# A change to a kernel

A Trainium2 kernel in raw Bass. Each change is traced through the code before it is run; then its result is given, and at the end why.

## The inputs

From the reference program:

~~~python
D_MODEL = 1024
BATCH = 1
SEQ = 512
DEPTH = 2
HEAD_DIM = 64
D_FF = 4 * D_MODEL
RMS_EPS = 1e-6
RWKV_HEADS = 8
RWKV_WIDTH = RWKV_HEADS * HEAD_DIM
RWKV_DECAY_LORA = 64
RWKV_A_LORA = 64
RWKV_GATE_LORA = 128
RWKV_GN_EPS = 6.4e-4
RWKV_SIZES = (RWKV_WIDTH, RWKV_WIDTH, RWKV_WIDTH, RWKV_DECAY_LORA, RWKV_A_LORA, RWKV_GATE_LORA)
RWKV_COLS = sum(RWKV_SIZES)
GDN_HEADS = 8
GDN_WIDTH = GDN_HEADS * HEAD_DIM
GDN_CONV = 4
GDN_CHUNK = 64
GDN_SIZES = (3 * GDN_WIDTH, GDN_HEADS, GDN_HEADS, GDN_WIDTH)
GDN_COLS = sum(GDN_SIZES)
EVEN_COLS = RWKV_COLS + GDN_COLS
EVEN_MIX_WIDTH = RWKV_WIDTH + GDN_WIDTH
DSA_HEADS = 8
DSA_KV_HEADS = 2
DSA_GROUP = DSA_HEADS // DSA_KV_HEADS
DSA_WIDTH = DSA_HEADS * HEAD_DIM
IDX_HEADS = 8
IDX_DIM = 64
DSA_TOPK_MAX = 256
DSA_Q_BLOCK = 128
MOBA_HEADS = 8
MOBA_WIDTH = MOBA_HEADS * HEAD_DIM
MOBA_BLOCK = 256
MOBA_TOPK = 3
MOBA_Q_BLOCK = 32
ODD_COLS = sum(ODD_SIZES)
ODD_MIX_WIDTH = DSA_WIDTH + MOBA_WIDTH
~~~

The reference program's inputs, by name, type and shape:

~~~text
x: float32 [1, 512, 1024]
norm1_g: float32 [2, 1024]
norm2_g: float32 [2, 1024]
mlp_w1: float32 [2, 1024, 4096]
mlp_w2: float32 [2, 4096, 1024]
ev_w_in: float32 [1, 1024, 3856]
ev_w_out: float32 [1, 1024, 1024]
rwkv_mu: float32 [1, 1792]
rwkv_w0: float32 [1, 512]
rwkv_w2: float32 [1, 64, 512]
rwkv_a0: float32 [1, 512]
rwkv_a2: float32 [1, 64, 512]
rwkv_g2: float32 [1, 128, 512]
rwkv_k_k: float32 [1, 512]
rwkv_k_a: float32 [1, 512]
rwkv_r_k: float32 [1, 8, 64]
rwkv_lnx_w: float32 [1, 512]
rwkv_lnx_b: float32 [1, 512]
gdn_conv_w: float32 [1, 4, 1536]
gdn_a_log: float32 [1, 8]
gdn_dt_bias: float32 [1, 8]
gdn_norm_w: float32 [1, 64]
od_w_in: float32 [1, 1024, 2888]
od_w_out: float32 [1, 1024, 1024]
dsa_q_norm: float32 [1, 64]
dsa_k_norm: float32 [1, 64]
idx_k_ln_w: float32 [1, 64]
idx_k_ln_b: float32 [1, 64]
moba_q_norm: float32 [1, 64]
moba_k_norm: float32 [1, 64]
~~~

## The kernel

This version passes the check below. Parts that the changes do not touch are left out, as marked.

~~~python
from contextlib import ExitStack, contextmanager
import numpy as np
import concourse.bass as bass
from concourse import mybir
F32 = mybir.dt.float32
F32R = mybir.dt.float32r
I32 = mybir.dt.int32
ALU = mybir.AluOpType
ACT = mybir.ActivationFunctionType
AX = mybir.AxisListType
P = 128
SEQ = 512
D = 1024
DFF = 4096
HD = 64
KT = D // P
TT = SEQ // P
W = SEQ
NH = 8
PAIRS = NH // 2
# ... lines 21 to 24 left out
UW = 256
USLOT = UW + NH
LEVELS = 6
RMS_EPS = 1e-6
# ... lines 29 to 64 left out
def trunk_kernel(nc, a, out):
    ctx = ExitStack()
    with ctx:
        def sem(name):
            return ctx.enter_context(nc.semaphore(name))
        ARENA, PARTS = 53000, 28224
        X_HI, PW_HI, X_LO = 6696, 12968, 46760
        with nc.sbuf_tensor("below_x_hi", [P, X_HI], F32), nc.sbuf_tensor("x_hi", [P, KT, W], F32R) as PH, \
                nc.sbuf_tensor("below_pw", [P, PW_HI - X_HI - KT * W], F32), \
                nc.sbuf_tensor("pw_hi", [P, 3, KT, P], F32R) as PWH, nc.sbuf_tensor("pw_lo", [P, 3, KT, P], F32R) as PWL:
            pass
        lower = ctx.enter_context(nc.sbuf_tensor("lower", [P, PARTS], F32))
        with nc.sbuf_tensor("below_x_lo", [P, X_LO - PARTS], F32), nc.sbuf_tensor("x_lo", [P, KT, W], F32R) as PL:
# ... lines 78 to 82 left out
        AH, AL, HL, HH = (parts(n_, 1, KT, W)[:, 0] for n_ in ("a_hi", "a_lo", "h_lo", "h_hi"))
        WHB, WLB = (ctx.enter_context(nc.sbuf_tensor(n_, [P, 2, KT * USLOT], F32R)) for n_ in ("w_hi", "w_lo"))
        ps = ctx.enter_context(nc.psum_tensor("ps", [P, 8, 512], F32))
        bank = [ps[:, i, :] for i in range(8)]
# ... lines 87 to 99 left out
        def wide(x):
            return x.rearrange("p n w -> p (n w)")
        XT = grid(carve(KT * W), KT, W)
        o_const = carve(4 * P)
        CONST = flat(o_const, 4 * P)
        IDENT, ONES, HEADS2, INCL = (flat(o_const + i * P, P) for i in range(4))
# ... lines 106 to 123 left out
        BETA, GLOG, GTMP, GCUM = by_chunk(NH), by_chunk(NH), by_chunk(NH), by_chunk(NH)
# ... lines 125 to 128 left out
        NMEAN, VAR, RSTD, UNUSED = small(NH), small(16), small(16), small(4)
# ... lines 130 to 143 left out
        RKV, GQKV = grid(o_rkv, 12, W), grid(o_gqkv, 12, W)
# ... lines 145 to 149 left out
        XIN = grid(o_gqkv, TT, D)
        PR, PR2 = flat(o_z, P), flat(o_z + P, P)
        SQ = [None] + [grid(o_ring + 4 * W, KT, W)] * 3
# ... lines 153 to 158 left out
        RS = [flat(carve(W), W)] + [flat(o_ring + 12 * W, W)] * 3
        JUNK, DIAG, ABF = flat(o_g, D), flat(o_bon, W), flat(o_gqkv + 8 * W, W)
        SQ_KK, SQ_GQ = [SQ_KKS[:, c * W:(c + 1) * W] for c in range(4)], [Z[:, c, :] for c in range(4)]
        SQ_GK = [WA, GD, G2, LW2]
        HALVES = (slice(0, HD), slice(HD, P))
# ... lines 164 to 192 left out
        RAW = flat(o_ht, 2 * KT * USLOT).rearrange("p (s k n) -> p s k n", s=2, k=KT)
# ... lines 194 to 200 left out
        o_bias = PARTS
        BIASW = P * TT * (TT + 1) // 2
        BIAS = grid(o_bias, 2, BIASW)
        o_att = o_bias + 2 * BIASW
        SQ1, SQK = [grid(o_att, 4, W), grid(o_att + 4 * W, 4, W)], grid(o_att + 9 * W, 2, W)
        RT = grid(o_att, 4, W)
        o_wh1, o_wl1 = PARTS + 4 * KT * W + KT * USLOT, PARTS + 4 * KT * W + 3 * KT * USLOT
        PT = [[grid(o_att, TT, W), grid(o_att + TT * W, TT, W)], [grid(o_wh1, TT, W), grid(o_wl1, TT, W)]]
        assert o_att + (2 * TT + 3) * W <= PARTS + 2 * KT * W
        ZB = [grid(o, 2, W) for o in (o_att + 2 * TT * W, o_ring + 16 * W, o_ring + 18 * W, o_score,
                                      o_score + 2 * W)]
        assert o_score + 4 * W <= PARTS
        NZ = len(ZB)
        PV = [L1[:, 20, :], flat(o_att + (2 * TT + 2) * W, W)]
        RB = DIST
        RSW = [flat(o_score + 4 * W + i * P, P) for i in range(3)]
        assert o_score + 4 * W + 3 * P <= PARTS
        OUTT = grid(work, TT, D)
        at = dict(norm1=0, norm2=16, mu=32, w0=46, a0=50, k_k=54, k_a=58, r_k=62, lnx_w=66,
# ... lines 220 to 222 left out
        def pc(name, i):
            return PC[:, at[name] + i:at[name] + i + 1]
# ... lines 225 to 228 left out
        bank_filled, bank_read = sem("bank_filled"), sem("bank_read")
# ... lines 230 to 244 left out
              for c in range(4)]
        tiles += [("GV0", 0, GDN_QKV + 1024, P)] + [("GV1", c, GDN_QKV + 1152 + c * P, P) for c in range(3)]
        tiles += [("Z", c, GDN_Z + c * P, P) for c in range(4)]
# ... lines 248 to 254 stand in the diff
        q_fin = 287
        VIW = P + NH
        u_out, u_mlp = [0, 48], [4, 52]
        u_ikv, u_iq, u_kv, u_dq, u_mq, u_mk, u_mv = 36, 37, 39, 40, 42, 44, [46, 47]
        (dma_gain, dma_par, dma_late, dma_out, ident, consts, squares, rms, h_ready, topk_rounds,
         pads_zero, lora_shifted, lora_act, conv_out, conv_used, kk_ready, sq_grp, rs_grp, bonus_in, gate_in, gate_ln,
         glog_ready, gcum_ready, l0_dve, l0_act, mix_ready, h1_ready, h_hi, h_lo, mix_hi, mix_lo, hi_ready,
         lo_ready, h1_sq, h1_hi, sq_sum, p_filled, pw_hi, pw_lo, p_hi, p_lo, token_sq, diag_ready) = (sem(n) for n in (
             "dma_gain dma_par dma_late dma_out ident consts squares rms h_ready topk_rounds "
             "pads_zero lora_shifted lora_act conv_out conv_used kk_ready sq_grp rs_grp bonus_in gate_in gate_ln "
             "glog_ready gcum_ready l0_dve l0_act mix_ready h1_ready h_hi h_lo mix_hi mix_lo hi_ready "
             "lo_ready h1_sq h1_hi sq_sum p_filled pw_hi pw_lo p_hi p_lo token_sq diag_ready").split())
        dma_x, p_read = [sem("dma_x0"), sem("dma_x1")], [sem("p_read_dve"), sem("p_read_act")]
        pr_full = [sem("pr_full0"), sem("pr_full1")]
        raw_full = [sem("raw_full0"), sem("raw_full1")]
# ... lines 270 to 278 left out
             "r_kk r_lt r_rbm r_kd r_mkv r_x1 r_ks r_u r_y r_rs e_state e_og e_oc "
             "e_sqg e_sqr e_var e_ln e_rstd e_on r_tr r_tg").split())
# ... lines 281 to 290 stand in the diff
        LAG = 2
        VALUES, SUMS = 7, 6
        def slope(b, p):
            return float(np.float32(2.0) ** np.float32(-0.5 * (2 * (b % PAIRS * 2 + p) + b // PAIRS + 1)))
# ... lines 295 to 301 stand in the diff
        ev, od = a["ev_w_in"][0], a["od_w_in"][0]
        def raw_count(u):
            return 16 * (u // 2 + 1) + (48 if u >= (u_ikv, u_kv)[u % 2] else 0)
        def unit_cols(u):
            return USLOT if u == u_ikv else UW
        def as_f32(x):
# ... lines 308 to 318 stand in the diff
        @block.sync
        def _(sp):
            def rows(dst, vec):
                sp.dma_start(dst, vec).then_inc(dma_par, 16)
# ... lines 323 to 398 left out
            for i in (1, 3):
                sp.wait_ge(fin_dve, i // 2 + 1)
                sp.dma_start(out[0, i * P:(i + 1) * P, 512:D], OUTT[:, i, 512:D]).then_inc(dma_out, 16)
            sp.wait_ge(dma_out, 16 * 2 * TT)
        @block.tensor
        def _(pe):
            def take(q, dyn=0):
                if q >= 8:
                    pe.wait_ge(bank_read, dyn + (q - 7))
                return bank[q % 8]
# ... lines 409 to 422 stand in the diff
                    if waits is not None:
                        waits[0](k)
                    pe.matmul(o, wh, xh, start=(i_ == 0), stop=False)
                    pe.matmul(o, wl, xh, start=False, stop=False)
                for i_, (k, wh, wl, xh, xl) in enumerate(pairs):
                    if waits is not None:
                        waits[1](k)
                    mm = pe.matmul(o, wh, xl, start=False, stop=(i_ == n_ - 1))
                return mm
# ... lines 432 to 441 left out
            def first_tiles():
# ... lines 443 to 449 left out
                for u in range(2):
                    for k in range(KT):
                        pe.wait_ge(p_read[0], p_reads(pq["x"] + k))
                        mm = pe.matmul(o[u], PWH[:, u, k, :], PL[:, k, :], start=False, stop=(k == KT - 1))
# ... lines 454 to 460 left out
            for k in range(KT):
# ... lines 462 to 464 left out
                for i in range(TT):
                    mm = pe.transpose(o[:, i * P:(i + 1) * P], XIN[:, i, k * P:(k + 1) * P], IDENT)
# ... lines 467 to 470 left out
            for i in range(TT):
                mm = pe.matmul(o[:, i * P:(i + 1) * P], ONES, DIAG[:, i * P:(i + 1) * P], start=True, stop=True)
# ... lines 473 to 481 left out
            for i in range(TT):
                mm = pe.transpose(o[:, 16 * i:16 * i + 16], ABF[0:16, i * P:(i + 1) * P], IDENT[0:16, 0:16])
# ... lines 484 to 502 left out
            for part in HALVES:
                for i, rows in enumerate(HALVES):
                    mm = pe.matmul(o[part, 64 + 32 * i:96 + 32 * i], HEADS2[:, rows], wide(GLOG),
# ... lines 506 to 527 left out
            def turn(b, src, done):
                for j in range(PAIRS):
                    mm = pe.transpose(bank[b][:, j * P:(j + 1) * P], src[:, j, :], IDENT)
# ... lines 531 to 533 left out
            def head_products(s, b, lhs, span, done):
                two = span.rearrange("p (a n) -> p a n", a=2)
                for j in range(PAIRS):
                    for k, first in ((0, 0), (1, 0), (0, 1), (1, 1)):
# ... lines 538 to 540 left out
                        mm = pe.matmul(ps[HALVES[k], b + p, j * P:(j + 1) * P].rearrange("p (a t) -> p a t", a=2),
# ... lines 542 to 632 left out
            def state_sums(s, k, reads_above=True):
# ... lines 634 to 636 left out
                def outer(b, lhs, rhs, start):
                    for j in range(PAIRS):
                        for p in range(2):
                            mm = pe.matmul(ps[HALVES[p], b, j * HD:(j + 1) * HD], lhs[part, j, p, :],
# ... lines 641 to 648 left out
            def half_added(k, b, mats, vals):
                part = HALVES[k]
                for h_ in range(NH):
                    j, q = h_ // 2, h_ % 2
                    mm = pe.matmul(ps[part, b, h_ * HD:(h_ + 1) * HD], mats[part, j, q, :], vals[part, j, q, :],
# ... lines 654 to 731 left out
            keep_busy(bank[3], 1)
# ... lines 733 to 735 left out
            pe.wait_ge(bank_read, Q0)
            pe.sem_inc(bank_filled, Q0)
            def split_unit(u, q, xh, xl, dyn_u=0, dyn_q=0, waits=None, ks=tuple(range(KT))):
                pe.wait_ge(lo_ready, dyn_u + (u + 1))
                for b in range(2):
                    cols = slice(b * P, (b + 1) * P)
# ... lines 742 to 750 stand in the diff
                    pe.wait_ge(bank_read, 48 + q_m2[1] + max(k, 3) + 1)
                    if half == 1 and b == 0:
                        pe.wait_ge(fin_act, TT)
                    for i in range(TT):
                        mm = pe.transpose(bank[(q_m2[1] + i) % 8][:, b * P:(b + 1) * P],
# ... lines 756 to 761 stand in the diff
                        split_unit(u_mlp[l] + v, q_m1[l] + 2 * v, AH, AL, i * 8, i * 16)
                    hidden = (lambda k: pe.wait_ge(h1_hi, i * 8 + (32 * l + k + 1)),
                              lambda k: pe.wait_ge(h1_ready, i * 8 + (32 * l + 4 + k + 1)))
                    for v in range(4):
                        split_unit(u_mlp[l] + 4 + v, q_m2[l] + 2 * v, HH, HL, i * 8, i * 16,
                                   hidden if v == 0 else None)
                n, u = 2 * l + 1, u_mlp[l]
# ... lines 769 to 775 stand in the diff
                        pe.matmul(o[:, :], w_low(u)[:, k, cols], AH[:, k, :], start=False, stop=False)
                pe.wait_ge(sq_sum, sums_to(n + 1))
                pe.matmul(sums[:, :], ONES, SQ[n][:, 0, :], start=True, stop=True).then_inc(bank_filled, 1)
# ... lines 779 to 801 stand in the diff
                for b in range(2):
                    cols = slice(b * P, (b + 1) * P)
                    products(take(q_m2[l] + 6 + b, 48)[:, :],
                             [(k, w_high(u)[:, k, cols], w_low(u)[:, k, cols], HH[:, k, :], HL[:, k, :])
                              for k in range(KT)]).then_inc(bank_filled, 1)
                    turned_tiles(1, range(2) if b == 0 else range(2, 4))
            def projected(l, xh, xl, waits, ks):
                for v in range(4):
                    split_unit(u_out[l] + v, q_out[l] + 2 * v, xh, xl, waits=waits if v == 0 else None, ks=ks)
# ... lines 811 to 832 stand in the diff
                products(take(q)[:, :], [(k, w_high(u)[:, k, cols], w_low(u)[:, k, cols], HH[:, k, :], HL[:, k, :])
                                         for k in range(KT)]).then_inc(bank_filled, 1)
            def mv(v):
                u = u_mv[v]
                pe.wait_ge(lo_ready, u + 1)
                for i in range(TT):
                    token_major(take(q_mv[v * TT + i])[:, 0:UW], i, w_high(u)[:, :, 0:UW],
                                w_low(u)[:, :, 0:UW])\
                        .then_inc(bank_filled, 1)
            def index_products(i):
                for hh in range(NH):
                    p, j = hh % 2, hh // 2
                    pe.matmul(take(q_idx[(i - 1) * NH + hh])[:, 0:P * (i + 1)],
                              L1[p * HD:(p + 1) * HD, 16 + j, i * P:(i + 1) * P],
                              L1[p * HD:(p + 1) * HD, 20, 0:P * (i + 1)],
# ... lines 848 to 854 stand in the diff
            pe.wait_ge(n_used, 1)
            pe.wait_ge(bank_read, q_iq[3] + 1)
# ... lines 857 to 860 left out
            def head_sums(n, q, x):
                pe.wait_ge(n_sq, n)
                for t in range(x.shape[1]):
                    pe.matmul(take(q + t)[:, :], HEADS2, x[:, t, :], start=True, stop=True)\
                        .then_inc(bank_filled, 1)
            for v in range(2):
                split_unit(u_dq + v, q_dq[2 * v], HH, HL)
# ... lines 868 to 888 left out
            def turned(n):
                i, rows, wdt = rows_of(n)
                for p in range(2):
# ... lines 892 to 894 left out
                    for s in range(i + 1):
                        mm = pe.transpose(bank[4 + p][:, s * P:(s + 1) * P],
                                          ZB[n % NZ][:, p, s * P:(s + 1) * P], IDENT)
                    mm.then_inc(at_t, 1)
            def values(b):
# ... lines 900 to 903 left out
                for s in range(TT):
                    for p in range(2):
                        mm = pe.matmul(bank[VALUES][p * HD:(p + 1) * HD, s * P:W],
# ... lines 907 to 910 left out
            def row_sums(n):
# ... lines 912 to 915 left out
                mm = pe.transpose(bank[SUMS][:, rows], RSW[n % 3], IDENT)
# ... lines 917 to 935 left out
        def _(act):
            t = Tally(act, act_step)
            def filled(q, dyn=0):
                act.wait_ge(bank_filled, dyn + (q + 1))
            def src(q):
                return bank[q % 8]
            for i, name in enumerate(("norm1_g", "norm2_g")):
                act.dma_start(PR[16 * i:16 * i + 16, :], a[name].rearrange("l (c p) -> (l c) p", p=P))\
                   .then_inc(dma_gain, 16)
            act.dma_start(XIN[:, :, 512:D], x_rows[:, :, 512:D]).then_inc(dma_x[1], 16)
            def norm(n, ready, between=lambda k: None):
# ... lines 947 to 955 stand in the diff
                act.activation(RS[n], src(q_norm[n])[:, :], ACT.Ln, bias=RMS_EPS, scale=1.0 / D)\
                   .then_inc(bank_read, 1)
                act.wait_ge(bank_read, q_norm[n] + 1)
                act.activation(RS[n], RS[n], ACT.Exp, scale=-0.5).then_inc(rms, 1)
            def weight_hi(u, dyn=0, q_done=None, dyn_q=0):
                act.wait_ge(raw_full[u % 2], dyn + raw_count(u))
                if q_done is not None:
# ... lines 963 to 972 stand in the diff
                if u >= 3:
                    act.wait_ge(p_filled, tile_q[u - 3] + 1)
                act.activation(PWH[:, u % 3, :, 0:w], PRAW[:, u % 2, :, 0:w], ACT.Copy).then_inc(pw_hi, 1)
            def inverse_norm(name, squared):
                q = pq[name]
                for c in range(4):
                    act.wait_ge(p_filled, q + c + 1)
                    act.activation(squared[c], bank[(q + c) % 8], ACT.Ln, bias=1e-6).then_inc(p_read[1], 1)
                act.wait_ge(p_read[1], p_reads(q + 3))
                for c in range(4):
                    last = act.activation(squared[c], squared[c], ACT.Exp, scale=-0.5)
# ... lines 984 to 1126 left out
            def turned_out(s):
                rows = slice(s * P, (s + 1) * P)
                act.wait_ge(f_tr, s + 1)
                for j in range(4):
                    last = act.activation(R[:, j, rows], bank[6][:, j * P:(j + 1) * P], ACT.Identity,
                                          bias=pc("lnx_b", j), scale=pc("lnx_w", j))
# ... lines 1133 to 1194 left out
            def norm_and_weights(l, n):
                def between(k):
                    if k % 2 == 1:
                        weight_hi(u_out[l] + k // 2 + 2, q_done=q_out[l] + k)
                norm(n, q_out[l], between)
            def mlp(l):
                def quarter(i, units):
                    for v in range(8):
                        if v < 4:
                            for b in (2 * v, 2 * v + 1):
                                sq = SQT[:, b % 4, :]
                                act.wait_ge(bank_read, i * 16 + (q_m1[l] + b + 1))
                                act.activation(sq, sq, ACT.Square).then_inc(h1_sq, 1)
                                act.wait_ge(h1_sq, i * 8 + (32 * l + b + 1))
                                act.activation(HH[:, b, :], sq, ACT.Copy).then_inc(h1_hi, 1)
                        if v < units:
# ... lines 1211 to 1242 stand in the diff
            for b in range(2):
                evacuate(q_iq[b], 16 + b)
            weight_hi(u_iq + 2, q_done=q_iq[1])
            def mv(v):
                for i in range(TT):
                    q = q_mv[v * TT + i]
                    filled(q)
                    act.activation(VALL[:, i, 512 + v * UW:512 + (v + 1) * UW],
                                   src(q)[:, 0:UW], ACT.Copy).then_inc(bank_read, 1)
            def inverse_rms(q, x):
                for c in range(x.shape[1]):
                    filled(q + c)
                    act.activation(x[:, c, :], src(q + c)[:, :], ACT.Ln, bias=RMS_EPS,
                                   scale=1.0 / HD).then_inc(bank_read, 1)
# ... lines 1257 to 1352 left out
        def _(dve):
            t = Tally(dve, dve_step)
            mul, add, sub = ALU.mult, ALU.add, ALU.subtract
            def filled(q, dyn=0):
                dve.wait_ge(bank_filled, dyn + (q + 1))
            def src(q):
                return bank[q % 8]
# ... lines 1360 to 1371 left out
                dve.scalar_tensor_tensor(out=PL[:, k, :], in0=o, scalar=pc("norm1", k), in1=as_f32(PH[:, k, :]),
                                         op0=mul, op1=sub).then_inc(p_read[0], 1)
# ... lines 1374 to 1391 left out
            def convolved(name, c, i):
                q, o = normed(name, c)
                dst = GQKV[:, i, :]
# ... lines 1395 to 1424 left out
            for i, col in enumerate((DQN, MQN)):
                half = slice(i * PAIRS, (i + 1) * PAIRS)
# ... lines 1427 to 1478 left out
            dve.scalar_tensor_tensor(out=wide(GQ), in0=wide(GQ), scalar=float(HD) ** -0.5,
                                     in1=wide(Z), op0=mul, op1=mul)
# ... lines 1481 to 1488 left out
            def gated_inputs():
                for c in range(4):
                    q = pq["Z"] + c
# ... lines 1492 to 1507 stand in the diff
                y = x[part, s, :].rearrange("p (j q) -> p j q", q=2)
                return y.unsqueeze(3).broadcast_to([part.stop - part.start, PAIRS, 2, n])
# ... lines 1510 to 1708 left out
            last_mixed()
            for i, k in enumerate(MIXED):
                dve.wait_ge(mix_hi, i + 1)
# ... lines 1712 to 1718 stand in the diff
            def residual(l):
                n = 2 * l + 1
# ... lines 1721 to 1733 stand in the diff
                    dve.wait_ge(h1_ready, i * 8 + (32 * l + b + 1))
                    dve.scalar_tensor_tensor(out=SQT[:, b % 4, :], in0=src(q)[:, :], scalar=0.0, in1=RS[2 * l + 1],
                                             op0=ALU.max, op1=mul).then_inc(bank_read, 1)
                def hidden_lo(i, b):
                    dve.wait_ge(h1_hi, i * 8 + (32 * l + b + 1))
                    dve.tensor_tensor(HL[:, b, :], SQT[:, b % 4, :], as_f32(HH[:, b, :]), sub).then_inc(h1_ready, 1)
# ... lines 1740 to 1745 left out
                def add_out(i, k):
                    filled(q_m2[l] + k, i * 16)
                    dve.tensor_tensor(XT[:, k, :], XT[:, k, :], src(q_m2[l] + k)[:, :], add)\
                       .then_inc(bank_read, 1)
                with dve.Fori(0, 3) as i:
                    last(i)
# ... lines 1752 to 1764 stand in the diff
            dve.scalar_tensor_tensor(out=IK, in0=src(q_ikm)[:, :], scalar=-1.0 / HD, in1=IK,
                                     op0=mul, op1=add).then_inc(ik_centred, 1)
            dve.wait_ge(ik_centred, 1)
            dve.sem_inc(bank_read, 1)
            dve.wait_ge(n_rs, 1)
            t.link(dve.scalar_tensor_tensor(out=IK, in0=IK, scalar=pc2(LNW), in1=SQ1[0][:, 0, :],
                                            op0=mul, op1=mul))
            dve.tensor_scalar(IK, IK, pc2(LNB), None, add).then_inc(n_used, 1)
            u = 0
            for i in range(1, TT):
                for hh in range(NH):
                    wdt = P * (i + 1)
                    dve.wait_ge(bank_read, q_idx[u] + 1)
# ... lines 1778 to 1846 left out
            def inverse(n):
                cols = slice(n % 8 * 2, n % 8 * 2 + 2)
# ... lines 1849 to 1876 left out
        def _(pool):
# ... lines 1878 to 1949 left out
            for s in range(TT):
# ... lines 1951 to 1959 left out
                else:
                    rows = slice(s * P, (s + 1) * P)
                    for j in range(PAIRS):
                        pool.tensor_scalar(BON[:, j, rows], BON[:, j, rows], pc("lnx_b", j), None, ALU.add)\
# ... lines 1964 to 1967 left out
            def weight_lo(u, dyn=0):
                pool.wait_ge(hi_ready, dyn + (u + 1))
                w = unit_cols(u)
                pool.tensor_tensor(w_low(u)[:, :, 0:w], RAW[:, u % 2, :, 0:w],
                                   as_f32(w_high(u)[:, :, 0:w]), ALU.subtract)\
                    .then_inc(lo_ready, 1)
            def weights(first, last):
                with pool.Fori(0, (last - first) // 2) as i:
# ... lines 1976 to 1989 stand in the diff
                d = SCORE[:, i - 1, P * i:P * (i + 1)]
                pool.affine_select(out=d, in_=d, pattern=[[-1, P]], compare_op=ALU.is_ge,
                                   fill=CAUSAL_FILL, base=0, channel_multiplier=1).then_inc(idx_masked, 1)
            weight_lo(u_dq + 1)
            weights(u_mq, u_out[1])
            weight_lo(u_out[1])
# ... lines 1996 to 2034 left out
~~~

## The check

Each version is built for the chip and then run in the instruction-level simulator with its race detector on. The run must end, and the outputs must be finite and agree with the reference within bounds. A version can fail by a data race, a semaphore race, a deadlock, NaN or inf, wrong values, a read of memory that it has not written, or a refusal by the build. The simulator fills memory that was never written with NaN and refuses most reads of bytes that still belong to an earlier tile.

## Change 1, to the kernel above

~~~diff
--- before.py
+++ after.py
@@ -248,7 +248,7 @@
         tile_q = [pq[n_] + c for n_, c, _, _ in tiles]
         q_out, q_m1, q_m2 = [71, 214], [80, 223], [88, 231]
         q_norm = [None, 79, 144, 222]
-        q_ik, q_v, q_ikm, q_iq, q_ikv = 145, 146, 148, [149, 150, 152, 153], 151
+        q_v, q_ik, q_ikm, q_iq, q_ikv = [145, 147], 146, 148, [149, 150, 152, 153], 151
         q_idx, q_k = [154 + u + u // NH for u in range(3 * NH)], [162, 171]
         q_dq, q_k2n, q_mq, q_dqn = [180, 181, 182, 183], 184, [186, 187, 192, 193], 188
         q_mk, q_mqn, q_mv, q_mkn = [194, 195, 200, 201], 196, [202, 203, 204, 205, 210, 211, 212, 213], 206
@@ -281,10 +281,10 @@
         (inv_m, inv_q0, inv_x, inv_xm, inv_y, inv_t, inv_q, inv_done) = (sem(n) for n in (
             "inv_m inv_q0 inv_x inv_xm inv_y inv_t inv_q inv_done").split())
         LAST = LEVELS - 1
-        (n_sq, n_rs, n_used, ik_centred, dist_ready, idx_acc, idx_masked,
+        (n_sq, n_rs, n_used, ik_centred, dist_ready, idx_acc, idx_masked, half_filled, half_added, half_ln,
          fin_turned, fin_act, fin_dve, r_rss, r_qs, bon_ready, at_qk, at_z, at_p, at_ri, at_t, at_rw, at_rs, at_rb, at_o, at_pv) = (
              sem(n) for n in (
-                 "n_sq n_rs n_used ik_centred dist_ready idx_acc idx_masked "
+                 "n_sq n_rs n_used ik_centred dist_ready idx_acc idx_masked half_filled half_added half_ln "
                  "fin_turned fin_act fin_dve r_rss r_qs bon_ready at_qk at_z at_p at_ri at_t at_rw at_rs at_rb at_o at_pv").split())
         at_pt = [sem("at_pt_act"), sem("at_pt_dve")]
         STEPS = 2 * PAIRS * TT
@@ -295,7 +295,11 @@
         MIXED = (4, 5, 6, 7, 0, 1, 2, 3)
         LAST_OR, SPARE = 2, (2, 0)
         def sums_to(n):
-            return (0, 0, KT - 1, 2 * KT - 4, 3 * KT - 5)[n]
+            return (0, 0, KT - 1, 2 * KT - 2, 3 * KT - 3)[n]
+        def split_to(n):
+            return (0, 0, KT, 3 * KT)[n]
+        def squares_to(n):
+            return (0, 0, KT, 2 * KT + 4)[n]
         def rows_of(n):
             return n % TT, slice((n % TT) * P, (n % TT + 1) * P), P * (n % TT + 1)
         block = ctx.enter_context(nc.Block())
@@ -308,11 +312,16 @@
             return x.bitcast(F32)
         def packed(slots, u):
             w = unit_cols(u)
-            return slots[:, u % 2, 0:KT * w].rearrange("p (k n) -> p k n", k=KT)
+            slot = u % 2 if u < u_ikv else 1 - u % 2
+            return slots[:, slot, 0:KT * w].rearrange("p (k n) -> p k n", k=KT)
         def w_high(u):
             return packed(WHB, u)
         def w_low(u):
             return packed(WLB, u)
+        def packed_in(parts_):
+            return wide(parts_)[:, 0:KT * UW].rearrange("p (k n) -> p k n", k=KT)
+        def columns_of(half):
+            return slice(half * (W // 2), (half + 1) * (W // 2))
         x_rows = a["x"][0].rearrange("(t p) d -> p t d", p=P)
         def kmaj(w):
             return w.rearrange("(k p) n -> p k n", p=P)
@@ -409,14 +418,15 @@
             def keep_busy(o, n):
                 for _ in range(n):
                     pe.matmul(o, ONES, CONST, start=True, stop=True)
-            def norm(n):
-                o = take(q_norm[n])
-                pe.wait_ge(sq_sum, sums_to(n + 1))
-                pe.matmul(o[:, :], ONES, SQ[n][:, 0, :], start=True, stop=False)
+            def half_sums(half):
+                cols = columns_of(half)
+                o = take(q_norm[2]) if half == 0 else bank[q_norm[2] % 8]
+                pe.wait_ge(sq_sum, sums_to(3) - (2 if half == 0 else 0))
+                pe.matmul(o[:, cols], ONES, SQ[2][:, 0, cols], start=True, stop=False)
                 for k in range(KT - 2, KT):
-                    pe.wait_ge(squares, KT * (n - 1) + k + 1)
-                    mm = pe.matmul(o[:, :], ONES, SQ[n][:, k, :], start=False, stop=(k == KT - 1))
-                mm.then_inc(bank_filled, 1)
+                    pe.wait_ge(squares, squares_to(2) + 4 * half + k + 1)
+                    mm = pe.matmul(o[:, cols], ONES, SQ[2][:, k, cols], start=False, stop=(k == KT - 1))
+                mm.then_inc(half_filled if half == 0 else bank_filled, 1)
             def products(o, pairs, waits=None):
                 n_ = len(pairs)
                 for i_, (k, wh, wl, xh, xl) in enumerate(pairs):
@@ -742,9 +752,20 @@
                     products(take(q + b, dyn_q)[:, :],
                              [(k, w_high(u)[:, k, cols], w_low(u)[:, k, cols], xh[:, k, :], xl[:, k, :])
                               for k in ks], waits if b == 0 else None).then_inc(bank_filled, 1)
-            def normed_split(n):
-                return (lambda k: pe.wait_ge(h_hi, KT * (n - 1) + k + 1),
-                        lambda k: pe.wait_ge(h_lo, KT * (n - 1) + k + 1))
+            def half_tile(o, half, wh, wl, xh, xl, waits=None, between=None):
+                x_cols = columns_of(half)
+                for k in range(KT):
+                    if waits is not None:
+                        pe.wait_ge(h_hi, waits + k + 1)
+                    pe.matmul(o[:, x_cols], wh[:, k, :], xh[:, k, x_cols], start=(k == 0), stop=False)
+                    pe.matmul(o[:, x_cols], wl[:, k, :], xh[:, k, x_cols], start=False, stop=False)
+                if between is not None:
+                    between()
+                for k in range(KT):
+                    if waits is not None:
+                        pe.wait_ge(h_lo, waits + k + 1)
+                    mm = pe.matmul(o[:, x_cols], wh[:, k, :], xl[:, k, x_cols], start=False, stop=(k == KT - 1))
+                return mm
             def turned_tiles(half, tiles_):
                 for b in tiles_:
                     k = 4 * half + b
@@ -756,6 +777,19 @@
                                           XT[:, k, i * P:(i + 1) * P], IDENT)
                         if b == 3:
                             mm.then_inc(fin_turned, 1)
+            def by_halves():
+                u0 = u_mlp[0] + 6
+                for half in range(2):
+                    for v, (wh, wl) in enumerate(((w_high(u0), w_low(u0)), (packed_in(AH), packed_in(AL)))):
+                        if half == 0:
+                            pe.wait_ge(lo_ready, 24 + (u0 + v + 1))
+                        for b in range(2):
+                            q = q_m2[0] + 4 + 2 * v + b
+                            o = take(q, 48) if half == 0 else bank[q % 8]
+                            cols = slice(b * P, (b + 1) * P)
+                            sums = (lambda: half_sums(0)) if half == 1 and v == 0 and b == 0 else None
+                            half_tile(o, half, wh[:, :, cols], wl[:, :, cols], HH, HL, between=sums)\
+                                .then_inc(half_filled if half == 0 else bank_filled, 1)
             def mlp(l):
                 def quarter(i, first):
                     for v in range(first, 4):
@@ -769,7 +803,7 @@
                 pe.wait_ge(lo_ready, u + 1)
                 sums, tile0, tile1 = take(q_norm[n]), take(q_m1[l]), take(q_m1[l] + 1)
                 for k in range(KT):
-                    pe.wait_ge(h_hi, KT * (n - 1) + k + 1)
+                    pe.wait_ge(h_hi, split_to(n) + k + 1)
                     for b, o in enumerate((tile0, tile1)):
                         cols = slice(b * P, (b + 1) * P)
                         pe.matmul(o[:, :], w_high(u)[:, k, cols], AH[:, k, :], start=(k == 0), stop=False)
@@ -779,23 +813,22 @@
                 for b, o in enumerate((tile0, tile1)):
                     cols = slice(b * P, (b + 1) * P)
                     for k in range(KT):
-                        pe.wait_ge(h_lo, KT * (n - 1) + k + 1)
+                        pe.wait_ge(h_lo, split_to(n) + k + 1)
                         mm = pe.matmul(o[:, :], w_high(u)[:, k, cols], AL[:, k, :], start=False,
                                        stop=(k == KT - 1))
                     mm.then_inc(bank_filled, 1)
                 quarter(0, 1)
-                if l == 0:
-                    with pe.Fori(1, 4) as i:
-                        quarter(i, 0)
-                    return
                 with pe.Fori(1, 3) as i:
                     quarter(i, 0)
                 for v in range(4):
                     split_unit(u_mlp[l] + v, q_m1[l] + 2 * v, AH, AL, 24, 48)
                 hidden = (lambda k: pe.wait_ge(h1_hi, 24 + (32 * l + k + 1)),
                           lambda k: pe.wait_ge(h1_ready, 24 + (32 * l + 4 + k + 1)))
-                for v in range(3):
+                for v in range(2 if l == 0 else 3):
                     split_unit(u_mlp[l] + 4 + v, q_m2[l] + 2 * v, HH, HL, 24, 48, hidden if v == 0 else None)
+                if l == 0:
+                    by_halves()
+                    return
                 turned_tiles(0, range(4))
                 u = u_mlp[l] + 7
                 pe.wait_ge(lo_ready, 24 + (u + 1))
@@ -811,22 +844,36 @@
                 mlp(l)
             projected(0, HH, HL, (lambda k: pe.wait_ge(mix_hi, MIXED.index(k) + 1),
                                   lambda k: pe.wait_ge(mix_lo, MIXED.index(k) + 1)), MIXED)
-            norm(2)
-            keep_busy(take(q_norm[2] + 1)[:, :], 5)
-            u = u_ikv
-            pe.wait_ge(lo_ready, u + 1)
-            products(take(q_ik)[:, :], [(k, w_high(u)[:, k, 0:P], w_low(u)[:, k, 0:P], HH[:, k, :],
-                                         HL[:, k, :]) for k in range(KT)], normed_split(2)).then_inc(bank_filled, 1)
             def token_major(o, i, wh, wl):
                 rows = slice(i * P, (i + 1) * P)
                 return products(o, [(k, HH[:, k, rows], HL[:, k, rows], wh[:, k, :], wl[:, k, :])
                                     for k in range(KT)])
-            for v in range(2):
-                o = take(q_v + v)
+            def index_key(half):
+                o = take(q_ik) if half == 0 else bank[q_ik % 8]
+                mm = half_tile(o, half, w_high(u_ikv)[:, :, 0:P], w_low(u_ikv)[:, :, 0:P], HH, HL,
+                               waits=split_to(2) + half * KT, between=(lambda: half_sums(1)) if half == 0 else None)
+                if half == 1:
+                    mm.then_inc(bank_filled, 1)
+            def value_tiles(v):
+                o = take(q_v[v])
                 for i in range(2):
-                    mm = token_major(o[:, i * VIW:(i + 1) * VIW], 2 * v + i, w_high(u)[:, :, P:USLOT],
-                                     w_low(u)[:, :, P:USLOT])
+                    mm = token_major(o[:, i * VIW:(i + 1) * VIW], 2 * v + i, w_high(u_ikv)[:, :, P:USLOT],
+                                     w_low(u_ikv)[:, :, P:USLOT])
                 mm.then_inc(bank_filled, 1)
+            def index_queries(half):
+                for b in range(2):
+                    cols = slice(b * P, (b + 1) * P)
+                    o = take(q_iq[b]) if half == 0 else bank[q_iq[b] % 8]
+                    mm = half_tile(o, half, w_high(u_iq)[:, :, cols], w_low(u_iq)[:, :, cols], HH, HL)
+                    if half == 1:
+                        mm.then_inc(bank_filled, 1)
+            pe.wait_ge(lo_ready, u_ikv + 1)
+            index_key(0)
+            value_tiles(0)
+            pe.wait_ge(lo_ready, u_iq + 1)
+            index_queries(0)
+            index_key(1)
+            value_tiles(1)
             def unit_tile(u, b, q):
                 cols = slice(b * P, (b + 1) * P)
                 pe.wait_ge(lo_ready, u + 1)
@@ -848,7 +895,7 @@
                               start=True, stop=True).then_inc(bank_filled, 1)
             pe.wait_ge(bank_read, q_ik + 1)
             pe.matmul(take(q_ikm)[:, :], HEADS2, L1[:, 20, :], start=True, stop=True).then_inc(bank_filled, 1)
-            split_unit(u_iq, q_iq[0], HH, HL)
+            index_queries(1)
             pe.wait_ge(n_sq, 1)
             pe.matmul(take(q_ikv)[:, :], HEADS2, SQ1[0][:, 0, :], start=True, stop=True).then_inc(bank_filled, 1)
             split_unit(u_iq + 1, q_iq[2], HH, HL)
@@ -947,9 +994,8 @@
                 for k in range(KT):
                     act.wait_ge(bank_read, ready + k + 1)
                     act.activation(SQ[n][:, k, :], XT[:, k, :], ACT.Square).then_inc(squares, 1)
-                    if n % 2 == 1:
-                        act.activation(AH[:, k, :], XT[:, k, :], ACT.Copy,
-                                       scale=pc("norm2", n // 2 * KT + k)).then_inc(h_hi, 1)
+                    act.activation(AH[:, k, :], XT[:, k, :], ACT.Copy,
+                                   scale=pc("norm2", n // 2 * KT + k)).then_inc(h_hi, 1)
                     between(k)
                 filled(q_norm[n])
                 act.wait_ge(bank_read, q_norm[n])
@@ -963,10 +1009,36 @@
                     filled(q_done, dyn_q)
                 w = unit_cols(u)
                 act.activation(w_high(u)[:, :, 0:w], RAW[:, u % 2, :, 0:w], ACT.Copy).then_inc(hi_ready, 1)
-            def h_split(n):
+            def spare_hi():
+                u = u_mlp[0] + 7
+                act.wait_ge(raw_full[u % 2], 3 * 64 + raw_count(u))
+                filled(q_m1[0] + 7, 48)
+                act.activation(packed_in(AH), RAW[:, u % 2, :, 0:UW], ACT.Copy).then_inc(hi_ready, 1)
+            def h_split(half):
+                cols = columns_of(half)
                 for k in range(KT):
-                    act.wait_ge(h_ready, k + 1)
-                    act.activation(HH[:, k, :], SQ[n][:, k, :], ACT.Copy).then_inc(h_hi, 1)
+                    act.wait_ge(h_ready, half * KT + k + 1)
+                    act.activation(HH[:, k, cols], SQ[2][:, k, cols], ACT.Copy).then_inc(h_hi, 1)
+            def half_square(half, k):
+                cols = columns_of(half)
+                if half == 0:
+                    act.wait_ge(half_added, k - 3)
+                else:
+                    act.wait_ge(bank_read, q_norm[2] - 8 + k + 1)
+                act.activation(SQ[2][:, k, cols], XT[:, k, cols], ACT.Square).then_inc(squares, 1)
+            def half_rms(half):
+                cols, o = columns_of(half), src(q_norm[2])
+                if half == 0:
+                    act.wait_ge(half_filled, 5)
+                    act.activation(RS[2][:, cols], o[:, cols], ACT.Ln, bias=RMS_EPS, scale=1.0 / D).then_inc(half_ln, 1)
+                else:
+                    filled(q_norm[2])
+                    act.wait_ge(bank_read, q_norm[2])
+                    act.activation(RS[2][:, cols], o[:, cols], ACT.Ln, bias=RMS_EPS, scale=1.0 / D).then_inc(half_ln, 1)
+                act.wait_ge(half_ln, half + 1)
+                if half == 1:
+                    act.sem_inc(bank_read, 1)
+                act.activation(RS[2][:, cols], RS[2][:, cols], ACT.Exp, scale=-0.5).then_inc(rms, 1)
             def tile_hi(u):
                 w = tiles[u][3]
                 act.wait_ge(pr_full[u % 2], 16 * (u // 2 + 1))
@@ -1211,32 +1283,49 @@
                             weight_hi(u_mlp[l] + 2 + v, i * 64, q_m1[l] + 2 * v + 1, i * 16)
                 with act.Fori(0, 3) as i:
                     quarter(i, 8)
-                quarter(3, 6)
+                quarter(3, 5 if l == 0 else 6)
             for k in MIXED:
                 act.wait_ge(mix_ready, 2 * TT - 1 if k >= 4 else 2 * TT)
                 act.activation(HH[:, k, :], (R if k < 4 else GQ)[:, k % 4, :], ACT.Copy).then_inc(mix_hi, 1)
             weight_hi(1)
             norm_and_weights(0, 1)
             mlp(0)
-            norm(2, q_norm[2] - 8,
-                 lambda k: weight_hi(u_ikv, q_done=q_norm[2] - 3) if k == 5 else
-                 act.activation(UNUSED, ONES[:, 0:4], ACT.Ln) if k == 6 else None)
-            h_split(2)
-            weight_hi(u_ikv + 1, q_done=q_norm[2] - 1)
+            spare_hi()
+            for k in range(4):
+                act.wait_ge(bank_read, q_norm[2] - 8 + k + 1)
+                act.activation(SQ[2][:, k, :], XT[:, k, :], ACT.Square).then_inc(squares, 1)
+            weight_hi(u_ikv, q_done=q_norm[2] - 5)
+            half_square(0, 4)
+            half_square(0, 5)
+            act.activation(UNUSED, ONES[:, 0:4], ACT.Ln)
+            half_square(0, 6)
+            half_square(0, 7)
+            half_rms(0)
+            half_square(1, 4)
+            h_split(0)
+            half_square(1, 5)
+            weight_hi(u_iq, q_done=q_norm[2] - 3)
+            half_square(1, 6)
+            act.activation(UNUSED, ONES[:, 0:4], ACT.Ln)
+            half_square(1, 7)
+            half_rms(1)
             def evacuate(q, tile):
                 filled(q)
                 act.activation(L1[:, tile, :], src(q)[:, :], ACT.Copy).then_inc(bank_read, 1)
-            evacuate(q_ik, 20)
-            for v in range(2):
-                filled(q_v + v)
+            def value_rows(v):
+                filled(q_v[v])
                 for i in range(2):
-                    vin = src(q_v + v)[:, i * VIW:i * VIW + P].rearrange("p (g d) -> p g d", g=2)
+                    vin = src(q_v[v])[:, i * VIW:i * VIW + P].rearrange("p (g d) -> p g d", g=2)
                     act.activation(VALL[:, 2 * v + i, 0:512].rearrange("p (g r d) -> p g r d", g=2, r=4),
                                    vin.unsqueeze(2).broadcast_to([P, 2, 4, HD]), ACT.Copy)
                 act.activation(IW[:, 2 * v:2 * v + 2, :],
-                               src(q_v + v)[:, 0:2 * VIW].rearrange("p (i c) -> p i c", i=2)[:, :, P:VIW],
+                               src(q_v[v])[:, 0:2 * VIW].rearrange("p (i c) -> p i c", i=2)[:, :, P:VIW],
                                ACT.Copy, scale=float(NH) ** -0.5).then_inc(bank_read, 1)
-            weight_hi(u_iq + 1, q_done=q_v + 1)
+            value_rows(0)
+            h_split(1)
+            evacuate(q_ik, 20)
+            value_rows(1)
+            weight_hi(u_iq + 1, q_done=q_v[1])
             act.wait_ge(ik_centred, 1)
             act.activation(SQ1[0][:, 0, :], L1[:, 20, :], ACT.Square).then_inc(n_sq, 1)
             act.wait_ge(bank_read, q_ikm + 1)
@@ -1492,16 +1581,17 @@
                     read0(dve.tensor_tensor(Z[:, c, :], filled0(q), RS[0], mul), q)
                 dve.wait_ge(p_read[1], sum(readers))
                 dve.sem_inc(bank_read, Q0)
-            def norm(n):
-                dst = SQ[n]
-                dve.wait_ge(rms, n + 1)
+            def normed_half(half):
+                cols = columns_of(half)
+                dve.wait_ge(rms, half + 3)
                 for k in range(KT):
-                    g = pc("norm1", (n // 2) * KT + k)
-                    dve.scalar_tensor_tensor(out=dst[:, k, :], in0=XT[:, k, :], scalar=g, in1=RS[n],
-                                             op0=mul, op1=mul).then_inc(h_ready, 1)
-                for k in range(KT):
-                    dve.wait_ge(h_hi, KT * (n - 1) + k + 1)
-                    dve.tensor_tensor(HL[:, k, :], dst[:, k, :], as_f32(HH[:, k, :]), sub).then_inc(h_lo, 1)
+                    dve.scalar_tensor_tensor(out=SQ[2][:, k, cols], in0=XT[:, k, cols], scalar=pc("norm1", KT + k),
+                                             in1=RS[2][:, cols], op0=mul, op1=mul).then_inc(h_ready, 1)
+            def low_half(half, ks):
+                cols = columns_of(half)
+                for k in ks:
+                    dve.wait_ge(h_hi, split_to(2) + half * KT + k + 1)
+                    dve.tensor_tensor(HL[:, k, cols], SQ[2][:, k, cols], as_f32(HH[:, k, cols]), sub).then_inc(h_lo, 1)
             def mask(m):
                 return m.unsqueeze(1).unsqueeze(1).broadcast_to([P, PAIRS, 2, HD])
             def per_head(x, s, n=HD, part=slice(0, P)):
@@ -1712,7 +1802,7 @@
                 dve.tensor_tensor(HL[:, k, :], (R if k < 4 else GQ)[:, k % 4, :], as_f32(HH[:, k, :]), sub)\
                    .then_inc(mix_lo, 1)
             def add_square(n, k):
-                dve.wait_ge(squares, KT * (n - 1) + k + 1)
+                dve.wait_ge(squares, squares_to(n) + k + 1)
                 if k > 1:
                     dve.wait_ge(sq_sum, sums_to(n) + k - 1)
                 dve.tensor_tensor(SQ[n][:, 0, :], SQ[n][:, 0, :], SQ[n][:, k, :], add).then_inc(sq_sum, 1)
@@ -1721,13 +1811,13 @@
                 for k in range(KT):
                     filled(q_out[l] + k)
                     dve.tensor_tensor(XT[:, k, :], XT[:, k, :], src(q_out[l] + k)[:, :], add).then_inc(bank_read, 1)
-                    dve.wait_ge(h_hi, KT * (n - 1) + k + 1)
+                    dve.wait_ge(h_hi, split_to(n) + k + 1)
                     dve.scalar_tensor_tensor(out=AL[:, k, :], in0=XT[:, k, :], scalar=pc("norm2", l * KT + k),
                                              in1=as_f32(AH[:, k, :]), op0=mul, op1=sub).then_inc(h_lo, 1)
                     if k > 0:
                         add_square(n, k)
             def mlp(l):
-                dve.wait_ge(rms, 2 * l + 2)
+                dve.wait_ge(rms, (2, 5)[l])
                 def relu(i, b):
                     q = q_m1[l] + b
                     filled(q, i * 16)
@@ -1752,13 +1842,46 @@
                     for k in range(KT):
                         add_out(i, k)
                 last(3)
-                for k in range(KT):
+                if l == 1:
+                    for k in range(KT):
+                        add_out(3, k)
+                    return
+                for k in range(4):
                     add_out(3, k)
-                    if l == 0 and 0 < k < KT - 2:
+                    if k > 0:
                         add_square(2, k)
+                def add_half(k, half):
+                    cols = columns_of(half)
+                    if half == 0:
+                        dve.wait_ge(half_filled, k - 3)
+                    else:
+                        filled(q_m2[0] + k, 48)
+                    dve.tensor_tensor(XT[:, k, cols], XT[:, k, cols], src(q_m2[0] + k)[:, cols], add)\
+                       .then_inc(half_added if half == 0 else bank_read, 1)
+                def add_half_square(k, half):
+                    cols = columns_of(half)
+                    dve.wait_ge(squares, squares_to(2) + 4 * half + k + 1)
+                    dve.wait_ge(sq_sum, sums_to(2) + 3 + 2 * half + k - 4)
+                    dve.tensor_tensor(SQ[2][:, 0, cols], SQ[2][:, 0, cols], SQ[2][:, k, cols], add).then_inc(sq_sum, 1)
+                add_half(4, 0)
+                add_half(5, 0)
+                add_half_square(4, 0)
+                add_half(6, 0)
+                add_half_square(5, 0)
+                add_half(7, 0)
+                add_half(4, 1)
+                normed_half(0)
+                add_half(5, 1)
+                add_half_square(4, 1)
+                low_half(0, range(4))
+                add_half(6, 1)
+                add_half_square(5, 1)
+                low_half(0, range(4, KT))
+                add_half(7, 1)
+                normed_half(1)
+                low_half(1, range(KT))
             residual(0)
             mlp(0)
-            norm(2)
             IK = L1[:, 20, :]
             filled(q_ikm)
             dve.wait_ge(bank_read, q_ikm)
@@ -1976,14 +2099,21 @@
                     weight_lo(first, i * 2)
                     weight_lo(first + 1, i * 2)
             weights(0, 2)
-            weights(2, u_ikv)
+            weights(2, u_ikv - 2)
+            weight_lo(u_ikv - 2)
+            pool.wait_ge(hi_ready, u_ikv)
+            u = u_mlp[0] + 7
+            pool.tensor_tensor(packed_in(AL), RAW[:, u % 2, :, 0:UW], as_f32(packed_in(AH)), ALU.subtract)\
+                .then_inc(lo_ready, 1)
             t.link(pool.iota(DIST.bitcast(I32), [[-1, W]], base=W - P, channel_multiplier=1))
             t.link(pool.tensor_copy(DIST, DIST.bitcast(I32)))
             pool.affine_select(out=DIST, in_=DIST, pattern=[[-1, W]], compare_op=ALU.is_ge, fill=FAR,
                                base=W - P, channel_multiplier=1).then_inc(dist_ready, 1)
             for u in range(u_ikv, u_dq + 1):
-                if u == u_ikv + 1:
+                if u == u_iq:
                     pool.wait_ge(h_lo, 2 * KT)
+                if u == u_iq + 1:
+                    pool.wait_ge(h_lo, 3 * KT)
                 weight_lo(u)
             for i in range(1, TT):
                 pool.wait_ge(idx_acc, NH * i)
~~~

### Trace

1. Hunks in order.
   - `q_v`, `q_ik`: tiles 145/147 and 146, on banks 1, 3 and 2.
   - New semaphores `half_filled`, `half_added`, `half_ln`.
   - `sums_to`, `split_to`, `squares_to`: new targets.
   - `packed`: the slot parity of `WHB`/`WLB` flips for u >= 36. `packed_in` lays a weight unit over AH/AL. `columns_of` selects half a row.
   - PE: `half_sums`, `half_tile`, `by_halves`, shortened `mlp(0)`, halved index key and queries.
   - ACT: `spare_hi`, half squares, `half_rms`, `h_split(half)`, `value_rows`, new `q_done` values.
   - DVE: half residual adds, square sums, norms and low parts.
   - Pool: unit 35's low part goes to AL, and there is a new `h_lo` wait.

2. Square counts. `squares` is 8 after n=1, then 9..12 for whole k=0..3, 13..16 for half 0 and 17..20 for half 1. `squares_to(3)` is 8+8+4=20, which matches. `sq_sum` is 7, then 10 after k=1..3. The four half sums wait for 10, 11, 12 and 13 and end at 14, which is `sums_to(3)`. `half_sums(0)` waits for 12 and `half_sums(1)` for 14. The counts agree.

3. Split and rms counts. `h_hi` and `h_lo` go 8, 16, 24, and n=3 starts from `split_to(3)`=24. `rms` is 2 after n=1, 3 and 4 from the halves, and 5 from norm 3. `normed_half` waits for 3 and 4, and `mlp` waits for `(2, 5)[l]`. These agree.

4. Tile counts. Half 1 of `by_halves` raises `bank_filled` to 141..144. `half_sums(1)` gives 145, `value_tiles(0)` 146, `index_key(1)` 147, `value_tiles(1)` 148, `q_ikm` 149, and the queries 150 and 151. On the read side, whole adds give 137..140, half-1 adds 141..144, and ACT's `sem_inc` 145 after its wait for 144. `value_rows(0)`, `evacuate` and `value_rows(1)` give 146..148. DVE waits for 148 before the 149th. Each counted increment follows the previous one.

5. Can the interleaving deadlock? `half_filled` reaches 4 without any DVE half add, so DVE can do 4..7 of half 0. ACT squares follow on `half_added`. `half_sums(0)` needs `sq_sum` 12 and `squares` 16, neither of which needs half 1. It gives `half_filled` 5, then rms 3. `half_sums(1)` follows the first phase of `index_key(0)`, which needs h_hi 9..16 from `h_split(0)`. Those need only `normed_half(0)`. `take(150)` needs `bank_read` 143, the half-1 add of k=6, whose PE tile is already filled. No cycle shows in the printed lines.

6. Does the half-1 write of HH/HL cross a read? `h_split(0)` writes columns 0:256 after `half_filled` 5, when all half-0 products are done. Half-1 products read columns 256:512. `h_split(1)` follows `filled(q_norm[2])`, which follows every half-1 product. `value_tiles(0)` and `index_queries(0)` read only columns 0:256. These closures rest on semaphores carried by the matmuls.

7. Bank 4: half 1 of tile 140 begins with `bank[q % 8]` and no wait, while DVE's `add_half(4, 0)` reads columns 0:256 of the same bank. `sq_sum` 12 is waited for only between the two phases, so the first sixteen matmuls are not ordered after that read. The Trainium skill's PSUM page guards by bank and quadrant, not by columns. Banks 5, 6 and 7 are covered by `sq_sum` 12 and `squares` 16. In time, three half tiles separate the fill of tile 140 from its second half, so a real overlap needs DVE to lag. This stays a possible conflict, not a certain one.

8. Spare unit. Local unit 11 is global unit 35. `spare_hi` waits for `raw_full` 192+96 and `filled(87, 48)`, after the last read of AH/AL by the up projection. It raises `hi_ready` to 36. Pool waits for 36, then writes AL and raises `lo_ready` to 36. PE waits for 24+12=36. AH is next written in norm 3. This closes.

9. Slots near the flip. Unit 34 is in slot 0. Unit 36 goes to slot 1, whose previous unit 33 made tiles 138 and 139, and `q_done`=139 covers them. Unit 37 goes to slot 0 after tile 141, unit 34's last. Unit 38 goes to slot 1 after tile 147, and unit 39 to slot 0 after tile 150. All are protected.

10. Slots far from the flip. From u=36 on, `1 - u % 2` applies for the rest of the kernel. Unit 47 (`u_mv[1]`) moves from slot 1 to slot 0, and unit 48 (`u_out[1]`) moves from slot 0 to slot 1. Does anything else use slot 1 by address? The lines `o_wh1, o_wl1 = PARTS + 4 * KT * W + KT * USLOT, PARTS + 4 * KT * W + 3 * KT * USLOT` name it. With KT*USLOT=2112, after the four split arrays these are w_hi slot 1 and w_lo slot 1. `PT[1]` is `[grid(o_wh1, TT, W), grid(o_wl1, TT, W)]`, and each grid takes 2048 of the 2112 words. No hunk changes these addresses.

11. Is unit 48 live while PT is used? Pool runs `weights(u_mq, u_out[1])` and then `weight_lo(u_out[1])` singly, apart from unit 49. That fits unit 48 waiting in slot 0 through attention while slot 1 serves as PT. Now `w_high(48)` and `w_low(48)` are exactly the PT[1] areas. Attention stores transposed probabilities there, replacing much of the unit. `projected(1)` then multiplies by `w_high(48)`/`w_low(48)`, guarded only by `lo_ready` 49, which was already met. The exact place of `weight_hi(48)` on ACT and the PT writers are in lines left out. The printed Pool order points to a load before attention.

12. How would this show? PE's projection reads come after its own PT reads, so the clobber can be fully ordered and finite. If Pool's low write is not ordered with the PT write, a race would be reported instead; those lines are left out. The first 256 columns of the layer-1 output projection would be built partly from probabilities.

13. Ranking: the slot flip against the fixed PT addresses damages results on every schedule if unit 48 is staged before attention. The bank-4 overlap is only possible in time. The forecast is finite but wrong values, with a race as the alternative.

Verdict before the run: it gives wrong values (chance of passing: 15 in 100).

### Result

The version failed with a data race.

~~~text
PsumBankConflict: PSUM bank conflict (core 0): PE WRITE(ps) and the earlier DVE READ(ps) both use PSUM bank 4, partitions 0-31, and nothing orders them: the earlier instruction is DVE instruction #550 and engine PE is only synchronized with DVE instructions through #542.
Prior Instruction I-11499 : DVE TensorTensor wait:S[half_filled]>=1 out=[dt.float32@lower_set+2048:[[28224, 128], [1, 256]]] in=[dt.float32@lower_set+2048:[[28224, 128], [1, 256]], dt.float32@ps_set+2048:[[4096, 128], [1, 256]]] op=AluOpType.add  update:S[half_added]++1
Current Instruction I-5557 :  PE Matmult out=[dt.float32@ps_set+2304:[[4096, 128], [1, 256]]] in=[dt.float32r@h_hi_set+256:[[4096, 128], [1, 256]], dt.float32r@w_hi_set:[[4224, 128], [1, 128]]] start_tensor_calc=True stop_tensor_calc=False tile_size=(128, 128) tile_position=(0, 0) 
~~~

## Trying a fix

Step 7: PE's I-5557 starts half 1 of tile 140 in bank 4, unordered after DVE #550, `add_half(4, 0)`; PE knows DVE through #542. Semaphore `half_added`, aliased past PE's like-named function, orders each tile. Step 10's slot fault, not yet reached, is mended by moving `PT[1]` to slot 0.

~~~diff
--- before.py
+++ after.py
@@ -205,5 +205,5 @@
         SQ1, SQK = [grid(o_att, 4, W), grid(o_att + 4 * W, 4, W)], grid(o_att + 9 * W, 2, W)
         RT = grid(o_att, 4, W)
-        o_wh1, o_wl1 = PARTS + 4 * KT * W + KT * USLOT, PARTS + 4 * KT * W + 3 * KT * USLOT
+        o_wh1, o_wl1 = PARTS + 4 * KT * W, PARTS + 4 * KT * W + 2 * KT * USLOT
         PT = [[grid(o_att, TT, W), grid(o_att + TT * W, TT, W)], [grid(o_wh1, TT, W), grid(o_wl1, TT, W)]]
         assert o_att + (2 * TT + 3) * W <= PARTS + 2 * KT * W
@@ -288,4 +288,5 @@
                  "fin_turned fin_act fin_dve r_rss r_qs bon_ready at_qk at_z at_p at_ri at_t at_rw at_rs at_rb at_o at_pv").split())
         at_pt = [sem("at_pt_act"), sem("at_pt_dve")]
+        half_0_added = half_added
         STEPS = 2 * PAIRS * TT
         LAG = 2
@@ -787,4 +788,6 @@
                             q = q_m2[0] + 4 + 2 * v + b
                             o = take(q, 48) if half == 0 else bank[q % 8]
+                            if half == 1:
+                                pe.wait_ge(half_0_added, 2 * v + b + 1)
                             cols = slice(b * P, (b + 1) * P)
                             sums = (lambda: half_sums(0)) if half == 1 and v == 0 and b == 0 else None
~~~

Each half-1 tile now waits for the add that read its half-0 columns. Those adds need only `half_filled` 1 to 4, already raised by PE, plus half-0 squares, so no cycle arises. `PT[1]` now shares slot 0 with unit 47, as it formerly did in slot 1, and unit 48 keeps slot 1. Left-out users of the slots, or of AH and AL while unit 35 occupies them, remain the risk. Chance of passing: 70 in 100.

The patched version passed the check.

The run confirms that the three hunks together pass; the patched version was not run on a chip. The waits cure the bank-4 fault. For tiles 141 to 143 they repeat the order that step 7 found. Tile 140's second half gives up its overlap with the half-0 add. The `PT[1]` hunk was not tested alone: calling it a fault assumes that left-out lines load unit 48 before attention, which is likely but unproven.

## Why change 1 failed

The deciding rule is the Trainium skill's PSUM page: engines are kept apart by bank and quadrant, not by address, so disjoint columns do not help. Before the change, PE wrote each of these tiles whole before DVE read it, and `take` made the bank's next tile wait for `bank_read`. The second pass skips `take`.

A chip is exposed too. If the read and write overlap in time, that page gives a `PSUM_COLLISION` error, and mostly wrong data for the colliding read.

The trace in hindsight. Step 7 found the exact pair, then ended with "This stays a possible conflict, not a certain one". It weighed a real overlap in time, while the message reports a missing order. The printed code already showed that on every schedule: the `else bank[q % 8]` branch has no wait, and `sq_sum` 12 comes after the first phase. Step 13 therefore ranked it below the slot fault, and the forecast went to wrong values. Even with both faults taken as certain, `by_halves` in layer 0 runs long before layer 1's output projection, so the bank conflict comes first.

Step 7's account of banks 5, 6 and 7 recounts correctly. `sq_sum` 12 follows `add_half(6, 0)`, and `squares` 16 follows `add_half(7, 0)`.

Step 8's "AH is next written in norm 3" holds for the name, not for the memory: `o_bias = PARTS` lays `BIAS` and the buffers at `o_att` over AH and AL, and ACT writes `SQ1[0]` there before norm 3. That write waits for `ik_centred`, which follows PE's last read of unit 35, so it is not a fault; the writers of `BIAS` are in lines left out.

The slot fault that steps 10 to 12 expect appeared in no message. The failing run stopped earlier, so it neither confirms nor refutes it. The patched version does not have that overlap, since `o_wh1, o_wl1` now name slot 0 while unit 48 sits in slot 1.

To carry over. When two engines access one bank and quadrant of PSUM, as when a tile is filled and evacuated by column halves, check that the later access is ordered after the earlier one, directly or through other waits. Judge this by the waits before the later access, not by columns or likely timing.
